# A change to a kernel

A Trainium2 kernel in raw Bass. Each change is traced through the code before it is run; then its result is given, and at the end why.

## The inputs

From the reference program:

~~~python
D_MODEL = 1024
BATCH = 1
SEQ = 1024
DEPTH = 1
DEC_BATCH = 8
DEC_SEQ = 8
PAST_LEN = 1024
PAGE_SIZE = 128
N_BRANCH = 3
BRANCH_W = 512
CONV_W = BRANCH_W
CONV_K = 31
HG_HEADS = 4
HG_DK = 128
HG_DV = 128
HG_CHUNK = 64
ATT_HEADS = 8
ATT_HD = 64
Q_BLOCK = 128
PEER_HEADS = 8
N_KEYS = 128
N_EXPERTS = N_KEYS * N_KEYS
PEER_DK = 256
PEER_TOPK = 16
PEER_BLOCK = 128
FORGET_BIAS_INIT = 3.0
EPS = 1e-6
GATE_FLOOR = 1e-20
MASK_VALUE = -1e30
IN_SIZES = (2 * CONV_W, HG_HEADS * HG_DK, HG_HEADS * HG_DK, HG_HEADS * HG_DV, HG_HEADS * HG_DV,
            ATT_HEADS * ATT_HD, ATT_HEADS * ATT_HD, ATT_HEADS * ATT_HD, ATT_HEADS, N_BRANCH * D_MODEL)
IN_COLS = sum(IN_SIZES)
kernel_name = 'hybrid_conv_hgrn2_fox_peer_step'
~~~

The reference program's inputs, by name, type and shape:

~~~text
x_prompt: float32 [1, 1024, 1024]
x_sample: float32 [8, 8, 1024]
cache_k: float32 [1, 80, 128, 8, 64]
cache_v: float32 [1, 80, 128, 8, 64]
cache_logf: float32 [1, 80, 128, 8]
state_conv: float32 [1, 8, 30, 512]
state_hgrn: float32 [1, 8, 4, 128, 128]
page_table: int32 [8, 8]
norm1_g: float32 [1, 1024]
w_in: float32 [1, 1024, 7688]
conv_dw: float32 [1, 31, 512]
conv_db: float32 [1, 512]
conv_ln_g: float32 [1, 512]
conv_ln_b: float32 [1, 512]
hg_lb_logits: float32 [1, 512]
hg_norm_g: float32 [1, 128]
att_fb: float32 [1, 8]
w_branch: float32 [1, 3, 512, 1024]
w_out: float32 [1, 1024, 1024]
norm2_g: float32 [1, 1024]
peer_wq: float32 [1, 1024, 2048]
peer_keys: float32 [1, 8, 2, 128, 128]
peer_u: float32 [1, 16384, 1024]
peer_v: float32 [1, 16384, 1024]
final_g: float32 [1024]
~~~

## The kernel

This version passes the check below. Parts that the changes do not touch are left out, as marked.

~~~python
from contextlib import ExitStack
import numpy as np
import concourse.bass as bass
from concourse import mybir
F32, I32, U32 = mybir.dt.float32, mybir.dt.int32, mybir.dt.uint32
ALU, ACT, AX = mybir.AluOpType, mybir.ActivationFunctionType, mybir.AxisListType
P = 128
D = 1024
KD = D // P
SEQ, DB, DT = 1024, 8, 8
NS = DB * DT
T = SEQ + NS
NT = 9
# ... lines 14 to 16 left out
THIRDS = ((0, 384), (384, 384), (768, 320))
CONV_K, HALO = 31, 30
EXT_S = HALO + DT
PAGES, PAGE, PHYS = 8, 128, 80
LEVELS = (32, 16, 8, 4, 2, 1)
# ... lines 22 to 24 left out
def after(n):
    return n + 1
class Link:
    def __init__(self, eng, sem, base=0):
        self.eng, self.sem, self.base, self.n = eng, sem, base, 0
# ... lines 30 to 33 left out
class Place:
    def __init__(self, nc, ctx, psum=None):
        self.nc, self.ctx, self.psum, self.banks, self.sems, self.start = nc, ctx, psum, 0, [], []
# ... lines 37 to 39 left out
    def bank(self, name, banks=1):
        self.banks += banks
        return self.psum[:, 512 * (self.banks - banks):512 * self.banks]
    def sem(self, name):
        self.sems.append(self.nc.alloc_semaphore(name))
        if "loaded" not in name:
            self.start.append(self.sems[-1])
        return self.sems[-1]
# ... lines 48 to 54 left out
        for n, sem in enumerate(self.start):
# ... lines 56 to 58 left out
def project(pe, weights, xT, banks, ready, chunks=THIRDS):
# ... lines 60 to 64 left out
def stage_norm(nc, io, keep):
    with ExitStack() as ctx:
# ... lines 67 to 71 left out
        x_loaded, w_loaded = [m.sem(f"n_x_loaded{t}") for t in range(NT)], m.sem("n_w_loaded")
# ... lines 73 to 76 left out
        def _(sp):
# ... lines 78 to 87 left out
        def _(act):
# ... lines 89 to 107 left out
        def _(dve):
# ... lines 109 to 117 left out
        def _(pe):
# ... lines 119 to 126 left out
def stage_hgrn(nc, io, keep):
    with ExitStack() as ctx:
# ... lines 129 to 131 left out
        f, gate, lf = m.sb("h_f", [P, T]), m.sb("h_gate", [P, T]), m.sb("h_lf", [P, T])
# ... lines 133 to 138 left out
        at = [m.sb(f"h_at{u}", [P, P]) for u in range(2)]
# ... lines 140 to 159 left out
        def halves(x, level):
            h = LEVELS[level]
            end = T if 2 * h <= DT else SEQ
# ... lines 163 to 165 left out
        def _(sp):
# ... lines 167 to 190 left out
        def _(pool):
            pool.memset(mean_w[:, :], 1.0 / P).then_inc(pool_done, 1)
        @block.tensor
        def _(pe):
            pe.wait_ge(pool_done, after(1))
            with pe.Fori(0, 4) as i:
# ... lines 197 to 215 left out
                def scores(t):
# ... lines 217 to 225 left out
                    first = 0 if t < NT - 1 else 3
# ... lines 227 to 270 left out
        def _(act):
            act.wait_ge(consts, after(80))
            with act.Fori(0, 4) as i:
# ... lines 274 to 286 left out
                for lv in range(NL):
                    end = T if 2 * LEVELS[lv] <= DT else SEQ
# ... lines 289 to 314 left out
        def _(dve):
# ... lines 316 to 326 left out
            with dve.Fori(0, 4) as i:
# ... lines 328 to 339 left out
                for lv in range(NL):
                    bl, br, ref = halves(b, lv)
                    xl, xr, _ = halves(qk[:, lv, :], lv)
# ... lines 343 to 350 left out
                for lv in range(NL):
                    kl, _, _ = halves(k, lv)
                    _, qr, _ = halves(q, lv)
                    xl, xr, _ = halves(qk[:, lv, :], lv)
# ... lines 355 to 359 left out
                def pick(t):
# ... lines 361 to 364 left out
                    first = 0 if t < NT - 1 else 3
# ... lines 366 to 371 left out
                for t in range(NT):
                    if t < NT - 1:
                        for c in range(2):
# ... lines 375 to 380 left out
                            end = t * P + c * 64 + 63
# ... lines 382 to 404 left out
                    last = dve.tensor_tensor(keep["branch"][c][:, bass.ds(i, 1), :], o[:, off:off + n].unsqueeze(1),
                                             gate[:, off:off + n].unsqueeze(1), ALU.mult)
                last.then_inc(y_ok, 1)
RING = 6
# ... lines 409 to 411 left out
GW = 3 * P
FOX = 12
BASES, FIRST = (0, 56, 124), (0, 68, 136)
CONSTS = 9
W = PAGES * PAGE
class Pace:
    def __init__(self, work):
        self.work, self.due = work, next(work, None)
    def to(self, slot):
# ... lines 421 to 424 left out
        self.eng, self.sem, self.n = eng, sem, 0
    def wait(self, back=0):
# ... lines 427 to 433 left out
        self.kind, self.n, self.slot, self.step = kind, n, slot, step
        self.z = self.gate = self.value = self.before_gate = self.before_value = self.before_th = None
class Plan:
    def __init__(self, g, start, conv, merge, tap, out, query):
        self.g, self.start, self.tap = g, start, tap
        self.tiles = [(j, 3 * g + j, P if 3 * g + j < 8 else NS) for j in range(3)]
        self.width = sum(n for _, _, n in self.tiles)
        self.full = sum(n for _, _, n in self.tiles if n == P)
        self.sample = self.width - self.full
        self.units, self.at = [], start
        self.parts = [(dc, nb) for nb in (1, 2, 0) for dc in range(KD)]
# ... lines 445 to 463 left out
        self.at = max(self.at, self.one("L", 1).slot + 8)
# ... lines 465 to 467 left out
        for unit in self.units:
# ... lines 469 to 472 left out
        filled = self.filled = [x for x in self.units if x.kind in "CM"]
        for z, unit in enumerate(filled):
            unit.z, unit.value = z, z % 2
            unit.before_value = unit.before_th = filled[z - 2] if z >= 2 else None
        self.out_step, self.query_step = out, query
# ... lines 478 to 484 stand in the diff
    def of(self, kind):
        return [x for x in self.units if x.kind == kind]
    def one(self, kind, n):
        return self.of(kind)[n]
class FoxPlan:
    def __init__(self, g, start, proj, step):
        self.g, self.start, self.proj, self.step = g, start, proj, step
        self.tiles = 3 if g < 2 else 2
        self.full, self.off, self.units = self.tiles * P, g * GW, 2 * self.tiles
        self.twice = step < 3
        self.first = 24 * g
        self.pair = proj + 2 + step * (self.units - 1) + 3
        self.end = start + 4 * self.pair + 8
# ... lines 498 to 514 left out
START = -900
BATCH = 13
FOX0, FOX1 = FoxPlan(0, START, 10, 2), FoxPlan(1, 0, 8, 2)
PLAN0, PLAN1 = Plan(0, START + 20, 10, 8, 20, 5, 4), Plan(1, FOX1.end, 4, 3, 12, 3, 3)
# ... lines 519 to 525 stand in the diff
    free, given, uses, last = list(range(RING)), [], {}, {}
    for at in range(17 * 64):
        free = [RING + x for x, (first, _) in enumerate(MORE) if first == at] + free
        while free[0] >= RING and MORE[free[0] - RING][1] <= at:
            free.pop(0)
        x = free.pop(0)
        uses[x] = uses.get(x, 0) + 1
        given.append((x, uses[x], last.get(x)))
# ... lines 534 to 539 stand in the diff
    return min(t * EXPERTS, 8 * EXPERTS + EXPERTS // 2)
def choose_at(t, at):
    first = CHOOSE.get(t, 26 if t == 1 else 14)
    return slots_to(max(t - 1, 0)) + first + (at - 14) * (118 - first) // 104
def stage_experts(nc, io, keep):
    with ExitStack() as ctx:
        m = Place(nc, ctx, keep["psum"])
        ident, xT, branch, groups = keep["ident"], keep["xT"], keep["branch"], keep["groups"]
# ... lines 548 to 560 left out
        wst = [m.sb(f"t_w{u}", [P, 12 * P]) for u in range(3)]
        tmp = m.sb("t_tmp", [P, 6 * GW])
        th, qT, s_ev = ([tmp[:, (2 * x + u) * GW:(2 * x + u + 1) * GW] for u in range(2)] for x in range(3))
# ... lines 564 to 566 left out
        banks = [[m.psum[:, 512 * u:512 * u + 512] for u in range(4)], pb, pb]
        pairs = [[m.psum[:, 0:1024], m.psum[:, 1024:2048]]] + 2 * [[m.psum[:, 2048:3072], m.psum[:, 3072:4096]]]
        scratch = [ring[:, :, :].rearrange("p r n -> p (r n)"), groups[0], groups[1]]
        normed = [x[:, 0:KD * GW].rearrange("p (k n) -> p k n", k=KD) for x in scratch]
# ... lines 571 to 573 left out
        ext_s = [scratch[2][:, 1184 + 304 * u:1488 + 304 * u].rearrange("p (b t) -> p b t", b=DB) for u in range(2)]
        acc_s, glu_s = scratch[2][:, 1792:1856].rearrange("p (b t) -> p b t", b=DB), scratch[2][:, 1856:1920]
        tail_p, tail_s = scratch[2][0:HALO, 1920:2432], scratch[2][0:NS, 2432:2944]
        hT, hx = xT, groups[2][0:NS, 16 * 320:16 * 320 + D].rearrange("p (k n) -> p k n", k=KD)
        xnT = [x[:, 0:KD, :] for x in branch]
# ... lines 579 to 584 left out
        vc = [groups[0][:, 4096 + 512 * n:4608 + 512 * n] for n in range(7)] + [groups[1][:, 3072:3584]]
        p, pT = groups[1][:, 3584:4672], groups[1][:, 4672:5824].rearrange("p (n r) -> p n r", n=9)
        bias_q, diag = groups[1][0:64, 5824:5952], groups[1][:, 5952:6080]
        lfc, c_all = tmp[0:64, 0:W], tmp[0:64, W:2 * W + NS]
        nmax, rsum, rinv = m.sb("g_nmax", [P, 1]), m.sb("g_rsum", [P, 1]), m.sb("g_rinv", [P, 1])
# ... lines 590 to 595 stand in the diff
        own, other = (slice(0, 64), slice(64, P)), (slice(64, P), slice(0, 64))
        heads, causal, fb = m.sb("f_heads", [P, 2, 8]), m.sb("f_causal", [P, P]), m.sb("f_fb", [P, 1])
        lf_tok = m.sb("f_lf_tok", [P, NT, 8])
# ... lines 599 to 603 left out
        def fox_parts(plan):
# ... lines 605 to 612 left out
            if plan.step >= 3:
                cuts[7], cuts[9] = cuts[6], cuts[8]
            return (cuts[0:2], cuts[2:4], cuts[4].rearrange("p (t c) -> p t c", c=P), cuts[5].rearrange("p (t c) -> p t c", c=P),
                    cuts[6:8], cuts[8:10], cuts[10:12], cuts[12])
        fox = [fox_parts(x) for x in FOXES]
# ... lines 618 to 624 stand in the diff
        lf_loaded = [m.sem(f"g_lf_loaded{n}") for n in range(PAGES)]
        h_stored, xn_stored = m.sem("t_h_stored"), [m.sem(f"t_xn_stored{j}") for j in range(3)]
        s_stored = [m.sem(f"t_s_stored{u}") for u in range(2)]
        stored, tails_stored = m.sem("p_stored"), m.sem("c_tails_stored")
        (consts, halved, row_free, dot_ok, gl_ok, act_ok, v_ok, yT_ok, acc_ps, y_ok, link, idx_ok, wd_ok, we_ok, w_ok, fss, fsd, frs) = (
            m.sem("p_" + x) for x in (
                "consts halved row_free dot_ok gl_ok act_ok v_ok yT_ok acc_ps y_ok link idx_ok wd_ok we_ok w_ok fss fsd frs").split())
        (g_z, v_z, th_ok, mg_ok, o_ps, res_ok, ss_ok, sd_ok, rs_ok, xn_ok, xt_ps, xt_ok, q_ps, q_ok, s_ps, s_part, s_ok, t_link, res_part) = (
            m.sem("t_" + x) for x in (
                "g_z v_z th_ok mg_ok o_ps res_ok ss_ok sd_ok rs_ok xn_ok xt_ps xt_ok q_ps q_ok s_ps s_part s_ok t_link res_part").split())
        (mean_set, tanh_ok, glu_ok, c_link, tails_ps, tail_ok, mean_ps, cen_ok, sq_ok, var_ps, std_ok, rec_ok, nrm_ok, sw_ok) = (
            m.sem("c_" + x) for x in "mean_set tanh_ok glu_ok c_link tails_ps tail_ok mean_ps cen_ok sq_ok var_ps std_ok rec_ok nrm_ok sw_ok".split())
        (idx_tmp, lf_ok, zeroed, c_ok, cn_ok, bk_ok, bq0, bq_ok, qr_ok, sc_ps, max_ok, exp_ok, ri_ok, diag_ok, ta_ps, tb_ps, ta_ok, tb_ok, tn_ok,
         pv, o_ok) = (
            m.sem("g_" + x) for x in (
                "idx_tmp lf_ok zeroed c_ok cn_ok bk_ok bq0 bq_ok qr_ok sc_ps max_ok exp_ok ri_ok diag_ok ta_ps tb_ps ta_ok tb_ok tn_ok pv o_ok").split())
        fw_loaded = [m.sem(f"f_w{u}_loaded") for u in range(3)]
        (fk_loaded, fvl_loaded, fc_loaded) = (m.sem("f_" + x + "_loaded") for x in "k v c".split())
        (f_consts, af_z, af_ok, e1_ok, lf_ok2, cs_ok, kbias_ok, lft, lft_ok, cs_stored, f_stored, fq_z, fk_z, fv_z, fq_ok, fk_ok, fv_ok,
         fkt_ps, fkt_ok, fbq_ok, fs_ps, fmax, fexp, fri, fdiag, fta_ps, ftb_ps, fta_ok, ftb_ok, fpv, fo_ok, new_ok, knew_ok) = (
            m.sem("f_" + x) for x in (
                "consts af_z af_ok e1_ok lf_ok cs_ok kbias_ok lft lft_ok cs_stored stored q_z k_z v_z q_ok k_ok v_ok kt_ps kt_ok bq_ok "
                "s_ps max exp ri diag ta_ps tb_ps ta_ok tb_ok pv o_ok new_ok knew_ok").split())
        block = m.block()
# ... lines 649 to 655 stand in the diff
            return 8 * g + (1, 1, 3)[g] * (c // 2)
        def gate_read(eng, plan, unit):
            g, x = plan.g, unit.before_gate
            if x is None:
                if g:
                    eng.wait_ge(fo_ok, after((12, 24, 32)[g]))
                else:
                    eng.wait_ge(af_ok, after(3))
                    eng.wait_ge(lft_ok, after(2))
            elif x.kind in "CM":
                eng.wait_ge(th_ok, after(28 * g + x.z + 1))
            elif x.kind == "T":
                eng.wait_ge(tail_ok, after(x.n + 1))
            elif x.n == 0:
                eng.wait_ge(cen_ok, after(g + 1))
            else:
                eng.wait_ge(std_ok, after(g + 1))
        def product_made(eng, plan, unit):
            if unit.kind == "M":
                eng.wait_ge(mg_ok, after(24 * plan.g + unit.n + 1))
            else:
# ... lines 677 to 685 stand in the diff
            if il < 0:
                i, v = divmod(il + FOX, 3)
                sp.wait_ge((fq_z, fk_z, fv_z)[v], after(4 * g + i + 1))
            elif il < 32:
                unit, second = owner(PLANS[g], il)
                if unit.kind == "C" and not second:
                    sp.wait_ge(g_z, after(28 * g + unit.z + 1))
                else:
                    sp.wait_ge(v_z, after(28 * g + unit.z + 1))
            elif il < 40:
                sp.wait_ge(o_ps, after(8 * g + il - 31))
            else:
                sp.wait_ge(s_ps, after(16 * g + il - 39))
        def owner(of, il):
            for unit in of.filled:
                first = chunk_of(of, unit) - FIRST[of.g]
# ... lines 702 to 716 left out
        def fox_sp(sp, plan):
            g, off, full, nt = plan.g, plan.off, plan.full, plan.tiles
            end = off + full
# ... lines 720 to 735 left out
            for i in range(4):
# ... lines 737 to 763 left out
                if g == 0:
                    for src, name in ((v_new[:, rows(i)], "new_v"), (k_tok_s[:, rows(i)], "new_k")):
                        sp.dma_start(io[name + "_sample"].rearrange("a b t h d -> (a b t) (h d)")[:, rows(i)], src).then_inc(f_stored, 16)
                if g == 0 and i == 0:
                    sp.wait_ge(lft_ok, after(2))
                    with nc.allow_non_contiguous_dma(reason="8 values per token"):
                        sp.dma_start(io["new_logf_prompt"].rearrange("a b (t p) h -> p (a b t) (h)", p=P), lf_tok[:, 0:8, :]).then_inc(f_stored, 16)
                        sp.dma_start(io["new_logf_sample"].rearrange("a b t h -> (a b t) h"), lf_tok[0:NS, 8, :]).then_inc(f_stored, 16)
# ... lines 772 to 774 left out
        def fox_weights(pe, g, i, v):
            if g == 0:
                if i:
                    pe.wait_ge(fw_loaded[v], 16 * i)
# ... lines 779 to 785 stand in the diff
            if g == 0:
                yield START
                for c, (o, n) in enumerate(THIRDS):
                    for k in range(KD):
                        last = pe.matmul(banks[0][c][:, 0:n], w_af[:, k * P:(k + 1) * P], xT[c][:, k, 0:n], start=(k == 0), stop=(k == KD - 1))
# ... lines 791 to 837 left out
        def fox_pe(pe, plan):
            g, off, full, nt = plan.g, plan.off, plan.full, plan.tiles
# ... lines 840 to 909 left out
        def fox_act(act, plan):
            g, off, full, nt = plan.g, plan.off, plan.full, plan.tiles
            qf, kf, vf, kt, pf, ptf, df, cg = fox[g]
            wide = m.psum[:, 2048:3072]
            def turned(i, n, half):
# ... lines 915 to 919 left out
                end = (t + 1) * P
# ... lines 921 to 984 left out
        def fox_dve(dve, plan):
            g, off, full, nt = plan.g, plan.off, plan.full, plan.tiles
# ... lines 987 to 1022 left out
            for i in range(4):
# ... lines 1024 to 1044 left out
                dve.tensor_copy(kt[:, 0:nt, :], pb[3][:, 0:full].rearrange("p (t c) -> p t c", t=nt)).then_inc(fkt_ok, 1)
                for n in range(plan.units + 3):
                    at = plan.score(i, n)
                    if plan.twice:
                        yield at
                        if 1 <= n <= plan.units:
                            largest(i, n - 1)
# ... lines 1052 to 1064 stand in the diff
                            yield at + 2
# ... lines 1066 to 1112 stand in the diff
                for half in range(P // n):
                    sp.dma_start(io["h_scratch"][t * P + half * n:t * P + half * n + n, :].rearrange("p (k n) -> p k n", k=KD),
                                 h_of(g, j, n)).then_inc(h_stored, 16)
            for j, t, n in plan.tiles:
                yield plan.norm + 3 * j + 5
                sp.wait_ge(xn_ok, after(3 * g + j + 1))
                for half in range(P // n):
# ... lines 1120 to 1128 stand in the diff
                sp.dma_start(io["s_scratch"][g * GW + first:g * GW + plan.full, cols].rearrange("(j p) k -> p j k", p=P),
                             s_ev[c % 2][:, first:plan.full].rearrange("p (j k) -> p j k", k=P)).then_inc(s_stored[c % 2], 16)
                if plan.full < GW:
# ... lines 1132 to 1134 left out
        def units_pe(pe, plan):
            g, n = plan.g, plan.width
            for unit in plan.units:
                gate = banks[g][unit.gate]
                if unit.kind in "CM":
                    k, value = chunk_of(plan, unit), banks[g][2 + unit.value]
                    end = 16 if unit.kind == "C" else 12
                    for c in range(end):
# ... lines 1143 to 1149 left out
                        if c == 8:
                            if unit.kind == "C":
                                chunk_loaded(pe, k + 1)
                            if unit.before_value:
                                product_made(pe, plan, unit.before_value)
                            if unit.kind == "M" and plan.parts[unit.n][1] == 2:
# ... lines 1156 to 1169 stand in the diff
                    yield unit.slot
                    gate_read(pe, plan, unit)
                    pe.wait_ge(glu_ok, after(4 * g + unit.n + 1))
                    pe.wait_ge(c_link, after(conv_ops(g) + 65 * unit.n + 3))
                    pe.transpose(gate[0:HALO, 0:P], ext[g][:, plan.full:plan.full + HALO], ident[:, :])
                    pe.transpose(gate[0:NS, P:2 * P], glu_s, ident[:, :]).then_inc(tails_ps, 1)
# ... lines 1176 to 1188 left out
        def rest_pe(pe, plan):
            g, n = plan.g, plan.width
            for cc in range(8):
# ... lines 1192 to 1196 left out
                if cc >= 4:
                    pe.wait_ge(res_ok, after(8 * g + cc - 3))
                for j, t, nj in plan.tiles:
                    for kk in range(KD):
# ... lines 1201 to 1207 stand in the diff
                pe.wait_ge(xn_ok, after(3 * g + j + 1))
                if j == 2:
                    pe.wait_ge(xt_ok, after(3 * g + 1))
                for kk in range(KD):
                    last = pe.transpose(pairs[g][j % 2][:, kk * P:kk * P + nj], normed[g][0:nj, kk, j * P:(j + 1) * P], ident[0:nj, 0:nj])
# ... lines 1213 to 1224 stand in the diff
                k = FIRST[g] + 40 + c
                for kk in range(KD):
                    if kk % 2 == 0:
                        yield plan.query + plan.query_step * c + kk // 2
                    if kk == 0:
                        chunk_loaded(pe, k)
                        if c == 0:
# ... lines 1232 to 1238 stand in the diff
            yield from scores(15)
        def units_act(act, plan):
# ... lines 1241 to 1247 stand in the diff
                    elif g == 2:
                        act.wait_ge(sc_ps, after(DB))
                    out = th[unit.z % 2][:, 0:n]
                    if unit.kind == "M":
                        act.activation(out, banks[g][unit.gate][:, 0:n], ACT.Tanh, scale=0.5).then_inc(th_ok, 1)
                    else:
                        act.activation(out, banks[g][unit.gate][:, 0:n], ACT.Tanh, scale=0.5).then_inc(tanh_ok, 1)
# ... lines 1255 to 1277 left out
        def rest_act(act, plan):
            g, n = plan.g, plan.width
            def turned(j, t, nj):
                yield plan.norm + 3 * j + 8
                act.wait_ge(xt_ps, after(3 * g + j + 1))
                act.activation(xnT[g][:, :, j * P:j * P + nj], pairs[g][j % 2].rearrange("p (k n) -> p k n", k=KD)[:, :, 0:nj], ACT.Copy).then_inc(xt_ok, 1)
            for j, t, nj in plan.tiles:
                yield plan.norm + 3 * j + 1
                act.wait_ge(res_ok, after(8 * (g + 1)))
                if j == 0:
                    act.wait_ge(h_stored, after(16 * 3 * g))
                    act.wait_ge(xn_ok, after(3 * g))
                act.activation(normed[g][0:nj, :, j * P:(j + 1) * P], h_of(g, j, nj), ACT.Square,
                               accum_out=stat[0:nj, j, 0:1]).then_inc(ss_ok, 1)
                act.wait_ge(ss_ok, after(3 * g + j + 1))
                act.activation(stat[0:nj, j, 1:2], stat[0:nj, j, 0:1], ACT.Sqrt, scale=1.0 / D, bias=keep["eps"][0:nj, 0:1]).then_inc(sd_ok, 1)
                if j:
# ... lines 1295 to 1301 stand in the diff
                if g == 0 and c == 0:
                    act.wait_ge(cs_stored, after(16 * 2))
                if first:
                    act.activation(s[:, c, :], banks[g][2 + c % 2][:, 0:P], ACT.Copy).then_inc(s_part, 1)
                if plan.full < GW:
# ... lines 1307 to 1313 stand in the diff
                if c:
                    yield from s_copy(c - 1)
            yield from s_copy(15)
# ... lines 1317 to 1323 stand in the diff
                dve.wait_ge(th_ok, after(28 * g + unit.z + 1))
                dve.wait_ge(v_z, after(28 * g + unit.z + 1))
                to, gate, value = merged[g][:, dc, 0:n], th[unit.z % 2][:, 0:n], banks[g][2 + unit.value][:, 0:n]
                if nb == 1:
                    dve.scalar_tensor_tensor(to, gate, 1.0, value, ALU.add, ALU.mult).then_inc(mg_ok, 1)
                else:
# ... lines 1330 to 1332 left out
                    dve.tensor_tensor(to, to, gate, ALU.add).then_inc(mg_ok, 1)
        def conv_ops(g):
            return (0, 132, 264, 524)[g]
        def conv_dve(dve, ch, plan):
            g, n, full = plan.g, plan.width, plan.full
            for i in range(4):
# ... lines 1339 to 1351 left out
                dve.wait_ge(v_z, after(28 * g + unit.z + 1))
                gate, value = th[unit.z % 2], banks[g][2 + unit.value]
                streams = [(ext[g][:, :], acc_p[g][:, 0:full], branch[g][:, 4 + i, 0:full], full)]
                if g == 2:
                    ch(dve.tensor_tensor(glu_s, gate[:, full:n], value[:, full:n], ALU.mult))
                    ch(dve.tensor_tensor(ext_s[i % 2][:, :, HALO:EXT_S], gate[:, full:n].rearrange("p (b t) -> p b t", b=DB),
                                         value[:, full:n].rearrange("p (b t) -> p b t", b=DB), ALU.mult))
                    streams.append((ext_s[i % 2], acc_s, branch[g][:, 4 + i, full:n].rearrange("p (b t) -> p b t", b=DB), DT))
                dve.tensor_tensor(ext[g][:, HALO:HALO + full], gate[:, 0:full], value[:, 0:full], ALU.mult).then_inc(glu_ok, 1)
                dve.wait_ge(glu_ok, after(4 * g + i + 1))
                ch.wait()
                if g < 2:
                    ch(dve.tensor_copy(tails[:, i, :], ext[g][:, full:full + HALO]))
                else:
                    dve.wait_ge(halo_loaded, 16 * (i + 1))
                if g == 0 and i == 0:
                    dve.wait_ge(consts, after(16 * CONSTS))
                for j in range(CONV_K):
                    yield unit.slot + unit.step + 2 + plan.tap * j // CONV_K
                    for win, part, end, wide in streams:
                        out = end if j == CONV_K - 1 else part
                        if j == 0:
                            ch(dve.tensor_scalar(out, win[:, 0:wide] if wide != DT else win[:, :, 0:DT], taps[:, i, 0:1],
# ... lines 1375 to 1389 left out
            dve.tensor_tensor(y, y, std[g][:, 0:n].unsqueeze(1).broadcast_to([P, 4, n]), ALU.mult).then_inc(nrm_ok, 1)
        def rest_dve(dve, plan):
            g, n = plan.g, plan.width
            for cc in range(8):
                yield plan.out + plan.out_step * (cc + 1) + 1
                dve.wait_ge(o_ps, after(8 * g + cc + 1))
                if cc == 0:
# ... lines 1397 to 1405 stand in the diff
                    dve.wait_ge(consts, after(16 * CONSTS))
                dve.wait_ge(sd_ok, after(3 * g + j + 1))
                dve.reciprocal(stat[0:nj, j, 1:2], stat[0:nj, j, 1:2]).then_inc(rs_ok, 1)
                dve.wait_ge(rs_ok, after(3 * g + j + 1))
                dve.scalar_tensor_tensor(normed[g][0:nj, :, j * P:(j + 1) * P], h_of(g, j, nj), stat[0:nj, j, 1:2],
                                         gain2[0:nj, :].rearrange("p (k n) -> p k n", k=KD), ALU.mult, ALU.mult).then_inc(xn_ok, 1)
        def choose_sp(sp, t, u):
            g, j = divmod(t, 3)
            yield choose_at(t, 8)
            sp.wait_ge(xn_stored[j], after(16 * (g + 1 + (t == 8))))
            if t == 0:
                sp.wait_ge(cs_stored, after(16 * 2))
            if t >= 2:
# ... lines 1419 to 1425 stand in the diff
                    sp.wait_ge(s_stored[half], after(16 * s_stored_by(g, 16)))
                sp.wait_ge(idx_ok, after(t + 1))
                sp.dma_start(s[:, :, :].rearrange("p c k -> p (c k)"), io["s_scratch"][t * P:(t + 1) * P, :]).then_inc(s_loaded, 16)
# ... lines 1429 to 1448 left out
        def choose_dve(dve, ch, t, u, half=0):
            step, part = step_of(t, half), part_of(t, half)
# ... lines 1451 to 1630 left out
        def sample_values(pe):
            for b in range(DB):
# ... lines 1633 to 1638 left out
                for x in range(4):
                    for n in range(9):
                        if n in (0, 4):
                            yield at + 2 * x + n // 4
                        width = P if n < 8 else NS
# ... lines 1644 to 1710 left out
        def _(sp):
            first = [Pace(fox_sp(sp, FOX0)), Pace(trunk_sp(sp, PLANS[0]))]
# ... lines 1713 to 1734 left out
        def _(pool):
# ... lines 1736 to 1741 left out
            for t, u, n, slots in tiles():
                if t == 8:
                    pool.wait_ge(halved, after(2))
                for c in range(slots):
# ... lines 1746 to 1748 left out
                    g, _, before = given[at]
# ... lines 1750 to 1763 left out
        def _(pe):
            first = [Pace(fox_project(pe, FOX0)), Pace(fox_pe(pe, FOX0)), Pace(units_pe(pe, PLANS[0])), Pace(rest_pe(pe, PLANS[0]))]
# ... lines 1766 to 1787 left out
        def _(act):
            first = [Pace(fox_act(act, FOX0)), Pace(units_act(act, PLANS[0])), Pace(swish_act(act, PLANS[0])), Pace(rest_act(act, PLANS[0]))]
# ... lines 1790 to 1796 left out
            for t, u, n, slots in tiles():
# ... lines 1798 to 1800 left out
                for c in range(slots):
# ... lines 1802 to 1804 left out
                    g, use, _ = given[at]
# ... lines 1806 to 1817 left out
        def _(dve):
            ch, t_ch, c_ch, g_ch = Chain(dve, link), Chain(dve, t_link), Chain(dve, c_link), Chain(dve, idx_tmp)
            first = [Pace(fox_dve(dve, FOX0)), Pace(units_dve(dve, t_ch, PLANS[0])), Pace(conv_dve(dve, c_ch, PLANS[0])), Pace(rest_dve(dve, PLANS[0]))]
# ... lines 1821 to 1837 left out
            for t, u, n, slots in tiles():
                work = ends + trunk + ([Pace(choose_dve(dve, ch, t + 1, 1 - u))] if t < 8 else [])
                dve.wait_ge(xnb_loaded[u], 16 * (t // 2 + 1))
                for c in range(slots):
                    at = slots_to(t) + c
                    g, use, _ = given[at]
# ... lines 1844 to 1857 left out
def build(nc, io, stages):
    with ExitStack() as ctx:
        m = Place(nc, ctx)
        for name, width in (("h_scratch", D), ("xn_scratch", D), ("s_scratch", 2 * D), ("v_scratch", 512)):
# ... lines 1862 to 1864 left out
        keep = {"ident": m.sb("ident", [P, P]), "eps": m.sb("eps", [P, 1]),
                "psum": ctx.enter_context(nc.psum_tensor("psum", [P, 8 * 512], F32))}
        groups = [m.sb(f"group{g}", [P, 20 * n]) for g, (_, n) in enumerate(THIRDS)]
# ... lines 1868 to 1881 left out
    def tiles(starts, width=P):
# ... lines 1883 to 1948 left out
    io = {k: nc.dram_tensor("in_" + k, v.shape, mybir.dt.from_np(v.dtype), kind="ExternalInput").ap() for k, v in arrays.items()}
    for name, shape in OUTPUTS:
        io[name] = nc.dram_tensor("out_" + name, shape, F32, kind="ExternalOutput").ap()
# ... lines 1952 to 1954 left out
~~~

## The check

Each version is built for the chip and then run in the instruction-level simulator with its race detector on. The run must end, and the outputs must be finite and agree with the reference within bounds. A version can fail by a data race, a semaphore race, a deadlock, NaN or inf, wrong values, a read of memory that it has not written, or a refusal by the build. The simulator fills memory that was never written with NaN and refuses most reads of bytes that still belong to an earlier tile. The race detector takes semaphore waits and drains, with what follows from them, as order. Queue order serves between TensorE's matmuls and transposes, except in the row-tile case below; on another engine it does not order a compute instruction's write after an earlier compute instruction's read, whatever the distance. It also counts as data races, when nothing orders them, two engines on one PSUM bank and 32-partition quadrant, reads included; two matmuls from different row tiles of one tiling mode into one bank and quadrant; and two Pool instructions in which different Q7 cores both read or both write the same 16 partitions, the cores being counted from each operand's start partition. A wait on an engine's compute instruction covers its earlier compute instructions. Most reads of SBUF or PSUM bytes last written under another tensor's name are refused, padding included.

## Change 1, to the kernel above

~~~diff
--- before.py
+++ after.py
@@ -478,7 +478,7 @@
         self.out = self.at + 3
         self.norm = self.out + 8 * out + 2
         self.query = self.norm + 16
-        self.end = self.query + 16 * query + 12
+        self.end = self.query + 16 * query + 13
     def add(self, kind, n, step):
         self.units.append(Unit(kind, n, self.at, step))
         self.at += step
@@ -519,7 +519,7 @@
 SAMPLE = PLAN1.end + 6
 FOX2 = FoxPlan(2, SAMPLE + DB * BATCH + 14, 7, 3)
 FOXES, PLANS = (FOX0, FOX1, FOX2), (PLAN0, PLAN1, Plan(2, FOX2.end, 4, 3, 11, 3, 2))
-CHOOSE = {3: PLAN1.end - 253, 6: PLANS[2].end - 637}
+CHOOSE = {3: PLAN1.end - 250, 6: PLANS[2].end - 634}
 MORE = ((0, SAMPLE + 8), (PLAN1.end + 8, FOX2.start - 12), (FOX2.start + 2, 2000), (FOX2.start + 2, 2000), (FOX2.start + 2, 2000))
 PLACES = RING + len(MORE)
 def places():
@@ -534,6 +534,19 @@
         last[x] = at
         free.append(x)
     return given, last
+def stream():
+    free, given, uses, last = [0, 1, 2], [], {}, {}
+    for g in range(3):
+        for il in range(BASES[g] - FIRST[g], 56):
+            if il == 32:
+                free, last[3] = [3] + free, None
+            x = free.pop(0)
+            uses[x] = uses.get(x, 0) + 1
+            given.append((x, uses[x], last.get(x)))
+            last[x] = len(given) - 1
+            free.append(x)
+        free.remove(3)
+    return given
 def tiles():
     return [(t, t % 2, P, EXPERTS) for t in range(8)] + [(8, 0, NS, EXPERTS // 2)]
 def slots_to(t):
@@ -590,6 +603,7 @@
         sps = m.psum[:, 2048:2048 + W + NS]
         po, pt_new = m.psum[:, 3136:3264], m.psum[:, 3264:3392]
         c_new, q_new, k_new, v_new = keep["c_new"], keep["q_new"], keep["k_new"], keep["v_new"]
+        chunks, more_w = stream(), [groups[1][:, 4608:5760], groups[0][:, 6144:7296], groups[1][:, 6144:7296]]
         given, last_use = places()
         row = [ring[:, x, :] for x in range(RING)] + [groups[2][:, 3840:5888], groups[1][:, 0:2 * D]] + [
             groups[0][:, 2 * D * x:2 * D * (x + 1)] for x in range(3)]
@@ -618,7 +632,7 @@
         k_tok_s = fox[0][7][0:NS, :]
         fox[0] = fox[0][:7] + (cs[:, 0:GW],)
         row_loaded = [m.sem(f"p_row_loaded{n}") for n in range(PLACES)]
-        w_loaded = [m.sem(f"t_w_loaded{u}") for u in range(3)]
+        w_loaded = [m.sem(f"t_w_loaded{u}") for u in range(4)]
         (x_loaded, s_loaded, h_loaded, halo_loaded) = (m.sem("p_" + x + "_loaded") for x in "x s h halo".split())
         xnb_loaded = [m.sem(f"p_xnb_loaded{u}") for u in range(2)]
         k_loaded, v_loaded = [m.sem(f"g_k{u}_loaded") for u in range(2)], m.sem("g_v_loaded")
@@ -649,7 +663,9 @@
         def h_of(g, j, n):
             return hT[g][0:n, :, j * P:(j + 1) * P] if n == P else hx
         def chunk_loaded(eng, k):
-            eng.wait_ge(w_loaded[k % 3], 16 * (k // 3 + 1))
+            eng.wait_ge(w_loaded[chunks[k][0]], 16 * chunks[k][1])
+        def buffer(k):
+            return wst[chunks[k][0]] if chunks[k][0] < 3 else more_w[sum(k >= x for x in BASES[1:])]
         def chunk_of(plan, unit):
             return FIRST[plan.g] + sum(2 if x.kind == "C" else 1 for x in plan.filled[:unit.z])
         def s_stored_by(g, c):
@@ -677,9 +693,15 @@
                 eng.wait_ge(glu_ok, after(4 * plan.g + unit.n + 1))
         def weights(sp, k, src, width, due):
             yield due
-            if k >= 3:
-                released(sp, k - 3)
-            sp.dma_start(wst[k % 3][:, 0:width], src).then_inc(w_loaded[k % 3], 16)
+            x, _, before = chunks[k]
+            g = sum(k >= b for b in BASES[1:])
+            if before is not None:
+                released(sp, before)
+            elif x == 3 and g == 0:
+                sp.wait_ge(fv_z, after(4))
+            elif x == 3:
+                sp.wait_ge(var_ps, after(g + 1))
+            sp.dma_start(buffer(k)[:, 0:width], src).then_inc(w_loaded[x], 16)
         def released(sp, k):
             g = sum(k >= x for x in BASES[1:])
             il = k - FIRST[g]
@@ -779,7 +801,7 @@
                 return w_fox[v]
             k = BASES[g] + 3 * i + v
             chunk_loaded(pe, k)
-            return wst[k % 3]
+            return buffer(k)
         def fox_project(pe, plan):
             g, off, full, nt = plan.g, plan.off, plan.full, plan.tiles
             kf, bank = fox[g][1], pb
@@ -1052,13 +1074,15 @@
                         yield at + 1
                         if 1 <= n <= plan.units:
                             shares(i, n - 1)
+                        if n == plan.units + 2:
+                            yield at + 3
                         if n >= 3:
                             out(i, n - 3)
                     elif n <= plan.units + 1:
                         yield at
                         if 1 <= n <= plan.units:
                             shares(i, n - 1)
-                        yield at + 1
+                        yield at + 1 + 2 * (n == plan.units + 1)
                         if n >= 2:
                             out(i, n - 2)
                         if n < plan.units:
@@ -1066,47 +1090,50 @@
                             largest(i, n)
         def trunk_sp(sp, plan):
             g = plan.g
-            if g == 2:
-                for i in range(2):
-                    yield plan.start - 2
-                    sp.wait_ge(fo_ok, after(32))
-                    sp.wait_ge(f_stored, after(16 * 58))
-                    sp.wait_ge(xn_stored[0], after(16 * 2))
-                    sp.wait_ge(h_stored, after(16 * 6))
-                    sp.dma_start(ext_s[i][:, :, 0:HALO], io["state_convT"][i * P:(i + 1) * P, :, :]).then_inc(halo_loaded, 16)
             for unit in plan.filled:
                 k = chunk_of(plan, unit)
                 if unit.kind == "C":
                     for v in range(2):
                         yield from weights(sp, k + v, io["w_conv"][(2 * unit.n + v) * P:(2 * unit.n + v + 1) * P, :], KD * P, unit.slot - 8)
+                    if g == 2 and unit.n == 0:
+                        yield plan.start - 2
+                        sp.wait_ge(fo_ok, after(32))
+                        sp.wait_ge(f_stored, after(16 * 58))
+                        sp.wait_ge(xn_stored[0], after(16 * 2))
+                        sp.wait_ge(h_stored, after(16 * 6))
+                        for i in range(2):
+                            sp.dma_start(ext_s[i][:, :, 0:HALO], io["state_convT"][i * P:(i + 1) * P, :, :]).then_inc(halo_loaded, 16)
                     if g == 2 and unit.n >= 2:
                         yield unit.slot
                         sp.wait_ge(glu_ok, after(4 * g + unit.n))
                         sp.dma_start(ext_s[unit.n % 2][:, :, 0:HALO], io["state_convT"][unit.n * P:(unit.n + 1) * P, :, :]).then_inc(halo_loaded, 16)
                 else:
+                    if g == 2 and unit.n == 18:
+                        yield unit.slot - 8
+                        sp.wait_ge(tail_ok, after(4))
+                        sp.dma_start(io["new_conv_prompt"][0, 0, :, :], tail_p[:, :]).then_inc(tails_stored, 16)
+                        for b in range(DB):
+                            sp.dma_start(io["new_conv_sample"][0, b, HALO - DT:HALO, :], tail_s[b * DT:(b + 1) * DT, :]).then_inc(tails_stored, 16)
+                    if unit.n == 21:
+                        yield unit.slot - 8
+                        sp.wait_ge(nrm_ok, after(g + 1))
+                        if g == 2:
+                            sp.wait_ge(tails_stored, after(16 * (2 + DB)))
+                        for j, t, n in plan.tiles:
+                            sp.dma_start(normed[g][0:n, :, j * P:(j + 1) * P],
+                                         io["x_all"][t * P:t * P + n, :].rearrange("p (k n) -> p k n", k=KD)).then_inc(x_loaded, 16)
                     dc, nb = plan.parts[unit.n]
                     yield from weights(sp, k, io["w_merge"][(3 * dc + nb) * P:(3 * dc + nb + 1) * P, :], 12 * P, unit.slot - 8)
-            if g == 2:
-                yield plan.one("M", 16).slot
-                sp.wait_ge(tail_ok, after(4))
-                sp.dma_start(io["new_conv_prompt"][0, 0, :, :], tail_p[:, :]).then_inc(tails_stored, 16)
-                for b in range(DB):
-                    sp.dma_start(io["new_conv_sample"][0, b, HALO - DT:HALO, :], tail_s[b * DT:(b + 1) * DT, :]).then_inc(tails_stored, 16)
             def out_weights(cc, due):
                 return weights(sp, FIRST[g] + 32 + cc, io["w_outs"][cc * P:(cc + 1) * P, :], 8 * P, due)
             def query_weights(c, due):
                 return weights(sp, FIRST[g] + 40 + c, io["w_query"][c * P:(c + 1) * P, :], 9 * P, due)
-            for cc in range(2):
-                yield from out_weights(cc, plan.out - 8)
-            yield plan.out - 1
-            sp.wait_ge(v_z, after(28 * (g + 1)))
-            for j, t, n in plan.tiles:
-                sp.dma_start(h_of(g, j, n),
-                             io["x_all"][t * P:t * P + n, :].rearrange("p (k n) -> p k n", k=KD)).then_inc(x_loaded, 16)
-            for cc in range(2, 8):
-                yield from out_weights(cc, plan.out + plan.out_step * (cc - 1))
-            for c in range(2):
-                yield from query_weights(c, plan.out + plan.out_step * (c + 7))
+            for cc in range(3):
+                yield from out_weights(cc, plan.out - 8 + 2 * cc)
+            for cc in range(3, 8):
+                yield from out_weights(cc, plan.out + plan.out_step * (cc - 2))
+            for c in range(3):
+                yield from query_weights(c, plan.out + plan.out_step * (c + 6))
             yield plan.norm
             sp.wait_ge(res_ok, after(8 * (g + 1)))
             for j, t, n in plan.tiles:
@@ -1120,9 +1147,9 @@
                     sp.dma_start(io["xn_scratch"][t * P + half * n:t * P + half * n + n, :].rearrange("p (k n) -> p k n", k=KD),
                                  normed[g][0:n, :, j * P:(j + 1) * P]).then_inc(xn_stored[j], 16)
             for c in range(16):
-                if c + 2 < 16:
-                    yield from query_weights(c + 2, plan.query + plan.query_step * (c + 1))
-                yield plan.query + plan.query_step * c + 10
+                if 0 < c < 14:
+                    yield from query_weights(c + 2, plan.query + plan.query_step * (c - 1) + 3)
+                yield plan.query + plan.query_step * c + 12
                 sp.wait_ge(s_ok, after(16 * g + c + 1))
                 first = P if g == 0 else 0
                 cols = slice(c * P, (c + 1) * P)
@@ -1156,14 +1183,14 @@
                                 pe.wait_ge(fo_ok, after((12, 24, 32)[g]))
                         if c < 8:
                             first = 4 + c if unit.kind == "M" else c
-                            last = pe.matmul(gate[:, 0:n], wst[k % 3][:, first * P:(first + 1) * P], xT[g][:, c, :], start=(c == 0), stop=(c == 7))
+                            last = pe.matmul(gate[:, 0:n], buffer(k)[:, first * P:(first + 1) * P], xT[g][:, c, :], start=(c == 0), stop=(c == 7))
                             if c == 7:
                                 last.then_inc(g_z, 1)
                         elif unit.kind == "M":
-                            last = pe.matmul(value[:, 0:n], wst[k % 3][:, (c - 8) * P:(c - 7) * P], branch[g][:, (4, 0, 8)[plan.parts[unit.n][1]] + c - 8, :],
+                            last = pe.matmul(value[:, 0:n], buffer(k)[:, (c - 8) * P:(c - 7) * P], branch[g][:, (4, 0, 8)[plan.parts[unit.n][1]] + c - 8, :],
                                              start=(c == 8), stop=(c == 11))
                         else:
-                            last = pe.matmul(value[:, 0:n], wst[(k + 1) % 3][:, (c - 8) * P:(c - 7) * P], xT[g][:, c - 8, :],
+                            last = pe.matmul(value[:, 0:n], buffer(k + 1)[:, (c - 8) * P:(c - 7) * P], xT[g][:, c - 8, :],
                                              start=(c == 8), stop=(c == 15))
                     last.then_inc(v_z, 1)
                 elif unit.kind == "T":
@@ -1201,7 +1228,7 @@
                         if (8 * j + kk) % 5 == 4:
                             yield plan.out + plan.out_step * cc + (8 * j + kk) // 5
                         last = pe.matmul(banks[g][cc % 4][0:nj, j * P:(j + 1) * P], merged[g][:, kk, j * P:j * P + nj],
-                                         wst[k % 3][:, kk * P:(kk + 1) * P], start=(kk == 0), stop=(kk == KD - 1))
+                                         buffer(k)[:, kk * P:(kk + 1) * P], start=(kk == 0), stop=(kk == KD - 1))
                 last.then_inc(o_ps, 1)
             for j, t, nj in plan.tiles:
                 yield plan.norm + 3 * j + 6
@@ -1213,12 +1240,12 @@
                 last.then_inc(xt_ps, 1)
             def scores(c):
                 k = FIRST[g] + 40 + c
-                yield plan.query + plan.query_step * c + 6
+                yield plan.query + plan.query_step * c + 7
                 pe.wait_ge(q_ok, after(16 * g + c + 1))
                 if c >= 2:
                     pe.wait_ge(s_ok, after(16 * g + c - 1))
                 for j, t, nj in plan.tiles:
-                    last = pe.matmul(banks[g][2 + c % 2][0:nj, j * P:(j + 1) * P], qT[c % 2][:, j * P:j * P + nj], wst[k % 3][:, KD * P:(KD + 1) * P],
+                    last = pe.matmul(banks[g][2 + c % 2][0:nj, j * P:(j + 1) * P], qT[c % 2][:, j * P:j * P + nj], buffer(k)[:, KD * P:(KD + 1) * P],
                                      start=True, stop=True)
                 last.then_inc(s_ps, 1)
             for c in range(16):
@@ -1232,7 +1259,7 @@
                             pe.wait_ge(xt_ok, after(3 * (g + 1)))
                         if c >= 2:
                             pe.wait_ge(q_ok, after(16 * g + c - 1))
-                    last = pe.matmul(banks[g][c % 2][:, 0:n], wst[k % 3][:, kk * P:(kk + 1) * P], xnT[g][:, kk, 0:n], start=(kk == 0), stop=(kk == KD - 1))
+                    last = pe.matmul(banks[g][c % 2][:, 0:n], buffer(k)[:, kk * P:(kk + 1) * P], xnT[g][:, kk, 0:n], start=(kk == 0), stop=(kk == KD - 1))
                 last.then_inc(q_ps, 1)
                 if c:
                     yield from scores(c - 1)
@@ -1241,7 +1268,7 @@
             g, n = plan.g, plan.width
             for unit in plan.units:
                 if unit.kind in "CM":
-                    yield unit.slot + unit.step * 8 // (16 if unit.kind == "C" else 12) + 1
+                    yield unit.slot + unit.step * 8 // (16 if unit.kind == "C" else 12) + 2
                     act.wait_ge(g_z, after(28 * g + unit.z + 1))
                     if unit.before_th:
                         product_made(act, plan, unit.before_th)
@@ -1295,7 +1322,7 @@
                     yield from turned(*plan.tiles[j - 1])
             yield from turned(*plan.tiles[2])
             def s_copy(c):
-                yield plan.query + plan.query_step * c + 8
+                yield plan.query + plan.query_step * c + 10
                 act.wait_ge(s_ps, after(16 * g + c + 1))
                 act.wait_ge(s_stored[c % 2], after(16 * s_stored_by(g, c)))
                 first = P if g == 0 else 0
@@ -1307,7 +1334,7 @@
                     act.activation(s_ev[c % 2][0:NS, 2 * P:GW], banks[g][2 + c % 2][0:NS, 2 * P:GW], ACT.Copy).then_inc(s_part, 1)
                 act.activation(s_ev[c % 2][:, first:plan.full], banks[g][2 + c % 2][:, first:plan.full], ACT.Copy).then_inc(s_ok, 1)
             for c in range(16):
-                yield plan.query + plan.query_step * c + 5
+                yield plan.query + plan.query_step * c + 6
                 act.wait_ge(q_ps, after(16 * g + c + 1))
                 act.wait_ge(s_ps, after(16 * g + max(c - 1, 0)))
                 act.activation(qT[c % 2][:, 0:n], banks[g][c % 2][:, 0:n], ACT.Copy).then_inc(q_ok, 1)
@@ -1317,7 +1344,7 @@
         def units_dve(dve, ch, plan):
             g, n = plan.g, plan.width
             for unit in plan.of("M"):
-                yield unit.slot + unit.step + 2
+                yield unit.slot + unit.step + 3
                 dc, nb = plan.parts[unit.n]
                 if unit.n == 0 and g == 2:
                     dve.wait_ge(pv, after(DB))
@@ -1397,9 +1424,10 @@
                     dve.wait_ge(x_loaded, 16 * 3 * (g + 1))
                 if plan.full < GW:
                     to = hx[0:NS, cc, :]
-                    dve.scalar_tensor_tensor(to, banks[g][cc % 4][0:NS, 2 * P:GW], 0.5, to, ALU.mult, ALU.add).then_inc(res_part, 1)
+                    dve.scalar_tensor_tensor(to, banks[g][cc % 4][0:NS, 2 * P:GW], 0.5, normed[g][0:NS, cc, 2 * P:GW],
+                                             ALU.mult, ALU.add).then_inc(res_part, 1)
                 to = hT[g][:, cc, 0:plan.full]
-                dve.scalar_tensor_tensor(to, banks[g][cc % 4][:, 0:plan.full], 0.5, to, ALU.mult, ALU.add).then_inc(res_ok, 1)
+                dve.scalar_tensor_tensor(to, banks[g][cc % 4][:, 0:plan.full], 0.5, normed[g][:, cc, 0:plan.full], ALU.mult, ALU.add).then_inc(res_ok, 1)
             for j, t, nj in plan.tiles:
                 yield plan.norm + 3 * j + 3
                 if g == 0 and j == 0:
@@ -1419,7 +1447,7 @@
                 sp.wait_ge(dot_ok, after(slots_to(t - 1)))
             sp.dma_start(xn[:, u, :], io["xn_scratch"][t * P:(t + 1) * P, :]).then_inc(xnb_loaded[u], 16)
             if t:
-                yield choose_at(t, 12)
+                yield choose_at(t, 14) - 6 + (t not in CHOOSE and t > 1)
                 if t >= 2:
                     sp.wait_ge(acc_ps, after(t - 1))
                 for half in range(2):
~~~

### Trace

1. Hunks in order.
- `self.end` is one slot later; both `CHOOSE` entries move by 3.
- `stream()` assigns weight chunks to buffers 0..3. `more_w` is three 1152-wide views of `groups`.
- `w_loaded` grows to 4 semaphores. `chunk_loaded`, `buffer` and `weights` use the new table.
- Every `wst[k % 3]` becomes `buffer(k)`.
- In `fox_dve` the last `out` of each pair moves later.
- In `trunk_sp` the halo loads, tail stores and x loads move. x goes into `normed[g]`, and `out_weights` and `query_weights` are loaded three ahead.
- Slots for ACT and DVE units, PE's scores and the q and s copies shift.
- The residual reads `normed[g]` and writes `hT` or `hx`.
- The `choose_sp` load of `s` moves.

2. The table. g=0 runs il 0..55, g=1 and g=2 run -12..55, giving 56+68+68 = 192 entries and matching `BASES` 0, 56, 124. Chunks 0, 1, 2 take x=0, 1, 2 with no predecessor. At il=32, x=3 goes in front. Chunk 32 takes x=3, use 1, before None. Chunk 33 then has before 30-1=29, chunk 34 has 30, chunk 35 has 31, chunk 36 has 32. Use counts of x=3 persist over g, so `16 * chunks[k][1]` keeps rising with the semaphore. `free.remove(3)` always finds 3. In g=1, chunk 56 reuses one of 0..2 after its last g=0 chunk.

3. Widths. Is a 12*P merge chunk ever put into a 1152 view? C and M together use il 0..31, so x=3 carries only `8 * P` = 1024 or `9 * P` = 1152 columns. Both fit.

4. What else lives in `more_w`? `hx` at 16*320 beside `hT` implies xT in the first 8n columns and branch in the last 12n. View 0, `groups[1]` 4608..5759, is then branch[1] slots 4..6, written by conv of g=1 after the query matmuls of g=0. That conv waits on a later `v_z`, which covers PE's earlier reads. Its earlier tenant is guarded by `sp.wait_ge(fv_z, after(4))`; by then SP has also passed `released` waits on `v_z`. Views 1 and 2 start at 6144, past normed (0..3071), with `var_ps` after(g+1) as guard. The conv scratch layout is in lines left out.

5. Does a weights wait close a cycle? Chunk 36 waits `o_ps` after(8g+1), the out of cc=0, whose chunk 32 is long issued. Chunk 40 waits cc=4, and chunk 42 waits cc=6 (38-31=7); chunk 39 for cc=7 was issued earlier. In the query loop `0 < c < 14` gives chunks c+2 = 3..15, and 0..2 are preloaded, so all 16 load. Store c waits for `s_ok` of c. PE reaches scores(c) after query c+1, whose chunk went out at iteration c-1. Chunk c+2 waits for scores(c-2), already behind. The last, c=15, needs only scores(15). No cycle.

6. One increment per semaphore in flight: a second load on `w_loaded[x]` needs `released(before)`, an instruction that itself came after `chunk_loaded` of that buffer. Thus two loads never share a semaphore in flight, the hazard that the Trainium skill's DMA page describes. This closes the semaphore question.

7. The x load into `normed[g]`. The old guard `v_z` 28*(g+1) protected xT; the new one is `nrm_ok` after(g+1) at M 21. Could SP hang there? M 16 onwards reads conv output after normalization, and weights through M 20 are already issued. The normalization does not need M 21. It is reachable.

8. Who still reads normed[g]? The `nrm_ok` instruction is the last of `conv_dve`, reading `std`; earlier conv reads on DVE and the PE mean and variance reads precede it. For g=2, `tail_p` 1920..2431 and `tail_s` 2432..2943 lie inside; `sp.wait_ge(tails_stored, after(16 * (2 + DB)))` covers them. Printed tail stores are 1+8 = 9; a tenth must sit in left-out lines, probably the copy of the retained sample history. If it were issued after the trunk this would hang; the printed lines do not show that.

9. For g=1, normed[1] covers hT[0], which the h stores read. The new DMA has no direct `h_stored` wait, and the old ACT write did. On issue order, the DMA page says completion is not FIFO, but also that within one queue of one SDMA engine an earlier descriptor has finished reading when a later one completes. Fox and conv of g=1 write scratch[1] over those bytes earlier and must have waited, but those lines are left out. For g=2, SP itself passed `h_stored` after(16 * 6). For g=0 nothing precedes. This stays a risk rather than a finding.

10. Does the residual overwrite xT or branch too early? DVE first does `dve.wait_ge(o_ps, after(8 * g + cc + 1))`. Out matmuls follow all unit matmuls on PE and a completion wait covers earlier ones. `hx` at 5120..6143 is branch[2] slots 8..11, last read by M matmuls. Conv slots 4..7 end at 5119. Closed.

11. Shapes: x is stored as [p, k, j*P+c]; the read `normed[g][:, cc, 0:plan.full]` has `hT`'s layout. The sample read `[0:NS, cc, 2P:GW]` is 128 wide and matches `hx[0:NS, cc, :]`. Inputs are one PSUM and one SBUF, legal for VectorE. `x_loaded` 48*(g+1) counts three DMAs per g. ACT's Square overwrites normed only after `res_ok` 8*(g+1), and `xn_ok` follows.

12. Halo: the four waits remain, issued once before both loads. The first C weights now go at start-8; chunk 136 waits on fox q of i=3, already projected. Tail store at M 18: `tail_ok` after(4) was awaited about there before, with M 16 and 17 weights already out.

13. Choose t=3: 2*128 + end - 250 - 6 = end, while the last s store is issued at query + 45 + 12 = end - 4. For t=6: 640 - 634 - 6 = 0, again end; store at query + 30 + 12 precedes end = query + 45. Other tiles load some slots earlier behind the same waits. The unit and fox shifts keep generator order and waits.

14. No certain fault appears. The riskiest new access is the x DMA into `normed[g]`, closed by `sp.wait_ge(nrm_ok, after(g + 1))` plus the `tails_stored` wait. What remains is hidden tenants of scratch and the extra views, where a data race would be the first failure. The forecast is a pass.

Verdict before the run: it passes the check (chance of passing: 73 in 100).

### Result

The version failed with a semaphore race.

~~~text
SemaphoreRace: DVE (I-38176) waits for semaphore $118 p_halo_loaded >= 16, which can be met by SP (I-4250) (incremented it to 16) and also by SP (I-4251) (incremented it to 32): on hardware the wait may pass after either.
~~~

## Trying a fix

DVE's wait for `p_halo_loaded` >= 16 is the one at i=0 in `conv_dve`; SP's I-4250 and I-4251 are the two loads of `for i in range(2)`, which raise it to 16 and 32 with no wait between them. Neither the wait nor the first load's completion precedes the second load. Before the change both loads preceded chunks 136 and 137; the strongly ordered completion of those chunks, passed on by `w_loaded` and `v_z`, likely put both increments before DVE's wait. Moving the loads behind the first C unit's weights removed that cover. The second load has to follow the first's full count, and a wait on SP supplies this while the weights stay early. The loads for units 2 and 3 follow only `glu_ok`, which DVE raises before its halo wait, so they get the same wait.

~~~diff
--- before.py
+++ after.py
@@ -1103,8 +1103,11 @@
                         sp.wait_ge(h_stored, after(16 * 6))
                         for i in range(2):
+                            if i:
+                                sp.wait_ge(halo_loaded, 16 * i)
                             sp.dma_start(ext_s[i][:, :, 0:HALO], io["state_convT"][i * P:(i + 1) * P, :, :]).then_inc(halo_loaded, 16)
                     if g == 2 and unit.n >= 2:
                         yield unit.slot
                         sp.wait_ge(glu_ok, after(4 * g + unit.n))
+                        sp.wait_ge(halo_loaded, 16 * unit.n)
                         sp.dma_start(ext_s[unit.n % 2][:, :, 0:HALO], io["state_convT"][unit.n * P:(unit.n + 1) * P, :, :]).then_inc(halo_loaded, 16)
                 else:
~~~

Each halo load now starts only after the counts 16, 32 and 48 of the loads before it, so every later increment follows those that DVE's wait counted. The new waits need only loads already issued on SP, so they close no cycle. What the race may have hid remains: the tenth increment of `tails_stored`, and the tenants of the extra weight views and of `normed[g]` in left-out lines. These weigh less than the cure. Chance of passing: 77 in 100.

The patched version passed the check.

The run confirms that ordered halo loads satisfy the simulator's check; nothing was run on a chip. The patch cures the fault and keeps the weights early, but gives up the overlap of the first two halo loads. The wait for units 2 and 3 was never tested alone. "Follow only `glu_ok`" is false: `released` waits in `weights` also precede those loads on SP. The account of the earlier cover remains a guess. "The second load has to follow the first's full count" is stricter than the rule: a second load ordered after DVE's wait, or one with a semaphore of its own, would be safe too.

## Why change 1 failed

An increment that a wait did not count is safe if it is ordered after the wait or after the counted increments. The DMA page gives the chip's side: two DMAs in flight on one semaphore can fill its count together, so a chip could read a stale halo. Before the change the repeated SP waits ordered nothing between the two loads; issue ahead of the first C weights likely protected the loads.

The trace in hindsight. Step 12 went wrong: "the four waits remain, issued once before both loads" tested whether those waits were kept, never which load could meet `dve.wait_ge(halo_loaded, 16 * (i + 1))`. It noted that the first C weights now go out at start-8, but did not ask whether the halo loads lost an order by following them. Step 6 applied the DMA page's one-semaphore rule to `w_loaded` only and then wrote "This closes the semaphore question", which is false: the same diff rewrote the `halo_loaded` loads.

Step 14 then named only a data race as the remaining failure, and "no certain fault" rested on that gap.

Two smaller statements were also wrong, though neither caused the failure. Step 6 says that a second load on `w_loaded[x]` needs `released(before)`, but the first load of buffer 3 in g = 1 and g = 2 has `before` None and waits for `var_ps` instead. Step 12 says that `tail_ok` was awaited about there before, but the old wait followed the whole `for unit in plan.filled` loop, after the weights of every merge unit.

The x loads of step 9 and the wait for ten tail stores in step 8, of which nine are printed, both stand unchanged in the patched version. That version passed, so the simulator found neither a race nor a hang there; this says nothing for the chip.

To carry over. When a change moves or merges DMA loads, list for every semaphore they increment which loads can be in flight together, and check that every increment that a wait does not count is ordered after that wait or after the increments that it counts, or that all of these increments are already ordered before the wait, as they likely were before this change. Waits on other, already met semaphores between two loads do not order their completions.
